# A change to a kernel

A Trainium2 kernel in Tile. Each change is traced through the code before it is run; then its result is given, and at the end why.

## The inputs

From the reference program:

~~~python
D_MODEL = 1024
BATCH = 1
SEQ = 256
DEPTH = 1
HEAD_DIM = 64
N_HEADS_A = D_MODEL // (2 * HEAD_DIM)
N_HEADS_B = D_MODEL // (2 * HEAD_DIM)
WIDTH_A = N_HEADS_A * HEAD_DIM
WIDTH_B = N_HEADS_B * HEAD_DIM
MIX_WIDTH = WIDTH_A + WIDTH_B
N_IDX_HEADS = 8
IDX_DIM = 64
TOPK_MAX = 256
D_FF = 2816
N_BUCKETS = 32
MAX_DISTANCE = 128
SPARSE_BLOCK = 32
SB_BLOCK = 128
N_SUBLAYERS = 3
N_MOD = 3 * N_SUBLAYERS
EPS = 1e-6
IN_SIZES = [WIDTH_A, WIDTH_A, WIDTH_A, N_IDX_HEADS * IDX_DIM, IDX_DIM, N_IDX_HEADS,
            WIDTH_B, WIDTH_B, WIDTH_B]
IN_COLS = sum(IN_SIZES)
IN_SPLITS = list(np.cumsum(IN_SIZES)[:-1])
DEPTH_2 = 2
N_A = DEPTH_2 // 2
N_B = DEPTH_2 - N_A
DIFF_HEADS = 8
DIFF_HEAD_DIM = 64
DIFF_V_DIM = 2 * DIFF_HEAD_DIM
DIFF_QK_WIDTH = DIFF_HEADS * 2 * DIFF_HEAD_DIM
DIFF_V_WIDTH = DIFF_HEADS * DIFF_V_DIM
MLA_HEADS = 8
MLA_NOPE = 128
MLA_ROPE = 64
MLA_V = 128
Q_LORA = 384
KV_LORA = 256
D_FF_2 = 4 * D_MODEL
ROPE_THETA = 10000.0
SUBLN_EPS = 1e-5
def setup_inputs(seed=0):
    out = dict(first_inputs(seed))
    for name, value in second_inputs(seed + 1).items():
        if name != "x":
            out[name + "_2"] = value
    return out
def setup_inputs(seed=0):
    import zlib
    import numpy as np
    out = dict(_drawn_inputs(seed))
    spreads = {}
    factors = {'g_out_b': 3.159,
     'attn_norm_g_2': 3.169,
     'lambda_q2_2': 8.0,
     'lambda_k2_2': 6.884,
     'subln_g_2': 4.569,
     'kv_in_norm_g_2': 8.0,
     'kv_norm_g_2': 8.0,
     'q_norm_g_2': 8.0,
     'mlp_norm_g_2': 2.743,
     'final_norm_g_2': 7.879,
     'lambda_q1_2': 6.194,
     'lambda_k1_2': 3.055}
    for name, (base, spread) in spreads.items():
        noise = np.random.default_rng([zlib.crc32(name.encode()), seed]).standard_normal(out[name].shape)
        drawn = base * np.exp(spread * noise) if base else spread * noise
        out[name] = __import__('jax').numpy.asarray(drawn.astype(out[name].dtype))
    for name, factor in factors.items():
        out[name] = (out[name] * factor).astype(out[name].dtype)
    return out
~~~

## The kernel

This version passes the check below. Parts that the changes do not touch are left out, as marked.

~~~python
import math
from contextlib import ExitStack
import numpy as np
import concourse.bass as bass
import concourse.tile as tile
from concourse import mybir
from concourse._compat import with_exitstack
F32 = mybir.dt.float32
F32R = mybir.dt.float32r
BF16 = mybir.dt.bfloat16
AF = mybir.ActivationFunctionType
ALU = mybir.AluOpType
PSUM = bass.MemoryType.PSUM
DRAM = bass.MemoryType.DRAM
P = 128
S = 256
D = 1024
KD = D // P
NFF = 2816 // P
NFF2 = 4096 // P
NEG = -1.0e30
TAKEN = -3.0e38
TOPK = 64
EPS = 1e-6
SUBLN_EPS = 1e-5
LAMBDA_INIT = 0.8 - 0.6 * math.exp(-0.0)
WI_SCALE = 512.0 ** -0.5
MLA_SCALE = 192.0 ** -0.5
BIASW = 384
NR = 7
NW = 10
AHEAD = NR - 2
RAWC = 1024
GRP = 4
M0 = 7
C_C = 0
C_GPRE = 8
C_GOUTA = 32
C_GOUTB = 36
C_ATT = 40
C_MLP = 56
C_KVIN = 72
C_KV = 80
C_QN = 82
C_SUB = 85
C_KIDX = 86
C_BADA = 87
NCOLS = 160
K_ID = 0
K_CM = 128
K_SM = 256
K_L = 384
K_ROPE = 512
NCONST = 768
def ffn_seq(M, start, grp):
    ops, d = [], 0
    for m in range(start, M):
        ops.append(("up", m))
        for _ in range(2 if m > start or not start else 0):
            if d < min(m, M - grp):
                ops.append(("dn", d))
                d += 1
    while d < M - grp:
        ops.append(("dn", d))
        d += 1
    return ops
def plan():
    out = []
    def ffn(f, start, ada):
        ada = list(ada)
        n = 0
        for op, m in ffn_seq(NFF, start, GRP) + [("dn", m) for m in range(NFF - GRP, NFF)]:
            keys = [("g", f, m), ("u", f, m)] if op == "up" else [("d", f, m)]
            for key in keys:
                out.append((key, 1024))
                n += 1
                if ada and n % 2 == 0:
                    out.append((ada.pop(0), 1024))
        assert not ada
    def mlp(l):
        for op, m in ffn_seq(NFF2, 0, GRP) + [("dn", m) for m in range(NFF2 - GRP, NFF2)]:
            out.append((("up" if op == "up" else "dn", l, m), 1024))
    def chunk(j):
        return [("ada", j, k) for k in range(8)]
# ... lines 85 to 129 left out
def stream_offsets():
    off, res = 0, []
    for key, n in plan():
        res.append((key, n, off))
        off += P * n
    return res, off
def pack_stream(a):
# ... lines 137 to 141 left out
    o_qa, o_ka, o_va, o_qi, o_ki, _, o_qb, o_kb, o_vb = offs[:9]
    def ktiles(w):
        return w.reshape(w.shape[0] // P, P, w.shape[1]).transpose(1, 0, 2)
    def piece(key):
# ... lines 146 to 150 left out
        elif n == "s0":
            _, k, q = key
            w = a["w_ffn_up" if q else "w_ffn_gate"][0, 0][P * k:P * k + P, :M0 * P]
        elif n == "ada":
            _, j, k = key
            w = a["w_ada"][0][P * k:P * k + P, 1024 * j:1024 * j + 1024]
        elif n in ("g", "u"):
            w = a["w_ffn_gate" if n == "g" else "w_ffn_up"][0, key[1]][:, P * key[2]:P * key[2] + P]
        elif n == "d":
            w = a["w_ffn_down"][0, key[1]][P * key[2]:P * key[2] + P]
# ... lines 161 to 187 left out
        elif n in ("uqr", "uqn"):
            w = a["w_uq_2"][0].reshape(384, 8, 192)
            if n == "uqr":
                w = w[:, :, 128:].reshape(384, 512)
                w = w[:256] if key[1] == 0 else w[256:]
            else:
                w = w[:, 2 * key[1]:2 * key[1] + 2, :128]
                w = w.reshape(3, P, 2, P).transpose(2, 0, 1, 3).reshape(768, P)
        elif n in ("ukvv", "ukn"):
            w = a["w_ukv_2"].reshape(256, 8, 256)
            if n == "ukvv":
                w = w[:, :, 128:].reshape(256, 1024)[P * key[1]:P * key[1] + P]
            else:
                w = w[:, 4 * key[1]:4 * key[1] + 4, :128]
                w = w.reshape(2, P, 4, P).transpose(2, 0, 1, 3).reshape(1024, P)
# ... lines 203 to 210 left out
def pack_cols(a):
    def col(v):
        return v.reshape(-1, P).T
    out = np.zeros((P, NCOLS), np.float32)
    kidx = a["g_kidx"].reshape(64)
    for o, v in ((C_C, a["c"]), (C_GPRE, a["g_pre"]), (C_GOUTA, a["g_out_a"]), (C_GOUTB, a["g_out_b"]),
                 (C_ATT, a["attn_norm_g_2"]), (C_MLP, a["mlp_norm_g_2"]), (C_KVIN, a["kv_in_norm_g_2"]),
                 (C_KV, a["kv_norm_g_2"]), (C_QN, a["q_norm_g_2"]), (C_SUB, a["subln_g_2"]),
                 (C_KIDX, np.concatenate([kidx, kidx])), (C_BADA, a["b_ada"])):
        v = col(np.ascontiguousarray(v))
        out[:, o:o + v.shape[1]] = v
    return out
# ... lines 223 to 237 left out
def pack_onehot():
    u = np.arange(BIASW)
    n = np.maximum(255 - u, 0)
    nf = np.maximum(n, 1).astype(np.float32)
    large = 16 + (np.log(nf / np.float32(16)) / np.float32(math.log(8.0)) * np.float32(16)).astype(np.int32)
    b = np.where(n < 16, n, np.minimum(large, 31))
    return (np.arange(32)[:, None] == b[None, :]).astype(np.float32)
@with_exitstack
def model_kernel(ctx, tc, x, stream, cols, const, rows, bada, relb, onehot, out):
    nc = tc.nc
    act, dve, pool, pe = nc.scalar, nc.vector, nc.gpsimd, nc.tensor
    cp = ctx.enter_context(tc.tile_pool(name="cp", bufs=1))
    rawp = ctx.enter_context(tc.tile_pool(name="rawp", bufs=4))
    whp = ctx.enter_context(tc.tile_pool(name="whp", bufs=NR))
    wlp = ctx.enter_context(tc.tile_pool(name="wlp", bufs=NR))
    bigp = ctx.enter_context(tc.tile_pool(name="bigp", bufs=6))
    wk = ctx.enter_context(tc.tile_pool(name="wk", bufs=2))
    sm = ctx.enter_context(tc.tile_pool(name="sm", bufs=24))
    dp = ctx.enter_context(tc.tile_pool(name="dp", bufs=1, space=DRAM))
    accp = ctx.enter_context(tc.tile_pool(name="accp", bufs=4, space=PSUM))
    mmp = ctx.enter_context(tc.tile_pool(name="mmp", bufs=4, space=PSUM))
    ctx.enter_context(tc.manual_schedule())
    def big(dt, name):
        return bigp.tile([P, 8, S], dt, tag="big", name=name)
    def w1k(name):
        return wk.tile([P, D], F32, tag="w1k", name=name, bufs=5)
    def w512(name):
        return wk.tile([P, 512], F32, tag="w512", name=name, bufs=NW)
    def w256(name):
        return wk.tile([P, S], F32, tag="w256", name=name, bufs=8)
    def w128(name):
        return wk.tile([P, P], F32, tag="w128", name=name, bufs=4)
    def fhl():
        fh = wk.tile([P, S], F32R, tag="fh", name="fh", bufs=GRP + 1)
        fl = wk.tile([P, S], F32R, tag="fl", name="fl", bufs=GRP + 1)
        return fh, fl
    def junk(n):
        return wk.tile([P, 512], BF16, tag="junk", name="junk", bufs=1)[:, 0:n]
    def small(n=1):
        return sm.tile([P, 8], F32, tag="sm", name="sm")[:, 0:n]
    def abank():
        return accp.tile([P, 512], F32, tag="acc", name="acc")
    def bank():
        return mmp.tile([P, 512], F32, tag="mm", name="mm")
    def new_n():
        return big(F32R, "nh"), big(F32R, "nl")
    def new_acc():
        return [[abank() for _ in range(2)] for _ in range(2)]
    def tk(t):
        return slice(t * P, (t + 1) * P)
    cl = cp.tile([P, NCOLS], F32, name="cl")
    nc.sync.dma_start(cl, cols)
    h = [cp.tile([P, D], F32, name=f"h{t}") for t in range(2)]
    nc.sync.dma_start(h[0], x[tk(0), :])
    kc = cp.tile([P, NCONST], F32, name="kc")
    nc.scalar.dma_start(kc, const)
    nc.scalar.dma_start(h[1], x[tk(1), :])
    lamin = cp.tile([P, S], F32, name="lamin")
# ... lines 296 to 299 left out
    ones = cp.tile([P, P], F32, name="ones")
    pool.memset(ones, 1.0)
    nones = cp.tile([P, P], F32, name="nones")
    pool.memset(nones, -1.0)
    nhalf = cp.tile([P, 4], F32, name="nhalf")
    pool.memset(nhalf, -0.5)
    identb = cp.tile([P, P], BF16, name="identb")
    cmaskb = cp.tile([P, P], BF16, name="cmaskb")
    smaskb = cp.tile([P, P], BF16, name="smaskb")
    items, _ = stream_offsets()
    st = {"i": 0, "w": 0, "rel": 0, "lo": "dve"}
    tiles = {}
    ada_acc = {}
    ada_end = {}
    bg = []
    def load(key, n, off):
        raw = w1k("raw0") if key[0] == "ad0" else rawp.tile([P, RAWC], F32, tag="raw", name="raw")
        nc.sync.dma_start(raw[:, 0:n], stream[off:off + P * n].rearrange("(p w) -> p w", p=P))
        return raw[:, 0:n]
    def ada_item(key, raw):
        if key[0] == "ad0":
# ... lines 321 to 323 left out
            for j in range(4):
# ... lines 325 to 327 left out
                if q == 0 and j < 2:
                    dve.tensor_scalar(a, r, c, None, op0=ALU.mult)
                else:
                    dve.scalar_tensor_tensor(a, r, c, a, op0=ALU.mult, op1=ALU.add)
            return
        _, j, k = key
# ... lines 334 to 336 left out
        if k == 0:
            dve.tensor_scalar(a, raw, sc[:, 0:1], None, op0=ALU.mult)
        else:
            dve.scalar_tensor_tensor(a, raw, sc[:, k:k + 1], a, op0=ALU.mult, op1=ALU.add)
        if k == 7:
            bg.append(ada_end[j](j, a))
    def pump_one():
        key, n, off = items[st["i"]]
        raw = load(key, n, off)
        st["i"] += 1
        if key[0] in ("ada", "ad0"):
            ada_item(key, raw)
            return
        wh = whp.tile([P, RAWC], F32R, tag="wh", name="wh")
        wl = wlp.tile([P, RAWC], F32R, tag="wl", name="wl")
        act.activation(wh[:, 0:n], raw, AF.Copy)
        if st["lo"] == "pool" or (st["lo"] == "alt" and st["w"] % 2):
            for c in (slice(0, n // 2), slice(n // 2, n)):
                pool.tensor_tensor(wl[:, c], raw[:, c], wh[:, c].bitcast(F32), op=ALU.subtract)
        else:
            dve.tensor_tensor(wl[:, 0:n], raw, wh[:, 0:n].bitcast(F32), op=ALU.subtract)
        st["w"] += 1
        tiles[key] = (wh, wl)
    def pump(ahead=AHEAD):
        while st["i"] < len(items):
            if items[st["i"]][0][0] not in ("ada", "ad0") and st["w"] >= st["rel"] + ahead:
                break
            pump_one()
    def weights(*key):
        while key not in tiles:
            pump_one()
        return tiles[key]
    pending = []
    def tick(rate=2):
        for g in list(bg):
            if next(g, StopIteration) is StopIteration:
                bg.remove(g)
        while pending and rate and pending[0][0]():
            g = pending.pop(0)[1]
            next(g)
            bg.append(g)
            rate -= 1
        pump()
    def begin(g):
        if next(g, StopIteration) is not StopIteration:
            bg.append(g)
    def done(rate=2):
        st["rel"] += 1
        tick(rate)
    def mm(o, l, r, start=False):
        pe.matmul(o, l, r, start=start, stop=True, skip_group_check=True)
    def mode_a(o, w, c0, n, k, first):
        (wh, wl), (nh, nl) = w, n
        mm(o, wh[:, c0:c0 + P], nh[:, k, :], start=first)
        mm(o, wh[:, c0:c0 + P], nl[:, k, :])
        mm(o, wl[:, c0:c0 + P], nh[:, k, :])
    def mode_b(os, xh, xl, w, c0, N, first):
        wh, wl = w
        for j, o in enumerate(os):
            mm(o, xh, wh[:, c0 + j * N:c0 + j * N + N], start=first)
        for j, o in enumerate(os):
            mm(o, xh, wl[:, c0 + j * N:c0 + j * N + N])
        for j, o in enumerate(os):
            mm(o, xl, wh[:, c0 + j * N:c0 + j * N + N])
    def down(acc, x_, w, first):
        for t in range(2):
            mode_b(acc[t], x_[0][:, tk(t)], x_[1][:, tk(t)], w, 0, 512, first)
    class Tail:
        def __init__(self, acc, ws, xs, first=False):
            self.acc, self.ws, self.xs, self.first = acc, ws, xs, first
            pump(NR)
        def go(self, t, nn, part=None):
            for j in (range(len(self.ws)) if part is None else part):
                x_ = self.xs[j]
                wh, wl = self.ws[j]
                c = slice(512 * nn, 512 * nn + 512)
                o = self.acc[t][nn]
                mm(o, x_[0][:, tk(t)], wh[:, c], start=self.first and j == 0)
                mm(o, x_[0][:, tk(t)], wl[:, c])
                mm(o, x_[1][:, tk(t)], wh[:, c])
                if t == 1 and nn == 1:
                    st["rel"] += 1
    def rsqrt(o, v):
        pool.tensor_tensor(o, v, nhalf[:, 0:v.shape[-1]], op=ALU.pow)
    def square_sum(p_, n, acc_, scale=None):
        act.activation(junk(p_.shape[-1]), p_, AF.Square, scale=1.0 / math.sqrt(n) if scale is None else scale,
                       accum_out=acc_)
    def inv_rms(ss, eps=EPS):
        v = small()
        if ss.shape[-1] == 2:
            dve.tensor_scalar(v, ss[:, 0:1], ss[:, 1:2], eps, op0=ALU.add, op1=ALU.add)
        else:
            dve.tensor_scalar(v, ss, eps, None, op0=ALU.add)
        r = small()
        rsqrt(r, v)
        return r
    def rms_of(parts, n, eps=EPS):
        ss = small(len(parts))
        for i, p_ in enumerate(parts):
            square_sum(p_, n, ss[:, i:i + 1])
        return inv_rms(ss, eps)
    def half(t, i):
        return h[t][:, i * 512:(i + 1) * 512]
    def transposes(src, n):
        tp = bank()
        for j in range(n):
            pe.transpose(tp[:, j * P:(j + 1) * P], src[:, j * P:(j + 1) * P], ident)
        return tp
    def gsplit(dh, dl, tp, g):
        act.activation(dh, tp, AF.Copy, scale=g)
        dve.scalar_tensor_tensor(dl, tp, g, dh.bitcast(F32), op0=ALU.mult, op1=ALU.subtract)
    def gsplits(dh, dl, tp, gcol):
        nb = dh.shape[1]
        for j in range(nb):
            act.activation(dh[:, j, :], tp[:, j * P:(j + 1) * P], AF.Copy, scale=cl[:, gcol + j:gcol + j + 1])
        for j in range(nb):
            dve.scalar_tensor_tensor(dl[:, j, :], tp[:, j * P:(j + 1) * P], cl[:, gcol + j:gcol + j + 1],
                                     dh[:, j, :].bitcast(F32), op0=ALU.mult, op1=ALU.subtract)
    def mod(i, hf, tp, on_act):
        y2 = w512("y2").rearrange("p (a b) -> p a b", a=4)
        for j in range(4):
            k = 4 * hf + j
            a, b = ac_a[:, i, k:k + 1], ac_b[:, i, k:k + 1]
            if on_act:
                act.activation(y2[:, j, :], tp[:, j * P:(j + 1) * P], AF.Identity, scale=a, bias=b)
            else:
                dve.tensor_scalar(y2[:, j, :], tp[:, j * P:(j + 1) * P], a, b, op0=ALU.mult, op1=ALU.add)
        return y2
    def evac_gain(n, t, hf, tp, gcol):
        gsplits(n[0][:, 4 * hf:4 * hf + 4, tk(t)], n[1][:, 4 * hf:4 * hf + 4, tk(t)], tp, gcol + 4 * hf)
    class Post:
        def __init__(self, acc, G, t):
            self.acc, self.G, self.t = acc[t], G, t
            self.ss, self.u = small(2), [None, None]
        def a(self, nn):
            square_sum(self.acc[nn], D, self.ss[:, nn:nn + 1])
            self.u[nn] = w512("u")
            dve.tensor_tensor(self.u[nn], self.acc[nn], self.G[:, nn * 512:(nn + 1) * 512], op=ALU.mult)
        def b(self):
            self.r = inv_rms(self.ss)
        def c(self, nn):
            hs = half(self.t, nn)
            dve.scalar_tensor_tensor(hs, self.u[nn], self.r, hs, op0=ALU.mult, op1=ALU.add)
    class Pre1:
        def __init__(self, i, n, t):
            self.i, self.n, self.t, self.ss = i, n, t, small(2)
            self.y, self.tp = [None, None], [None, None]
        def stat(self, hf):
            square_sum(half(self.t, hf), D, self.ss[:, hf:hf + 1])
        def r_(self):
            self.r = inv_rms(self.ss)
        def yy(self, hf):
            self.y[hf] = w512("y")
            dve.tensor_scalar(self.y[hf], half(self.t, hf), self.r, None, op0=ALU.mult)
        def T(self, hf):
            self.tp[hf] = transposes(self.y[hf], 4)
        def M(self):
            self.y2 = [mod(self.i, hf, self.tp[hf], hf == 1) for hf in range(2)]
        def E(self, hf):
            dh, dl = (x_[:, 4 * hf:4 * hf + 4, tk(self.t)] for x_ in self.n)
            act.activation(dh, self.y2[hf], AF.Copy)
            dve.tensor_tensor(dl, self.y2[hf], dh.bitcast(F32), op=ALU.subtract)
    def enter_block1(tail, acc, G, i, n, mid):
        p0, p1 = Post(acc, G, 0), Post(acc, G, 1)
        q0, q1 = Pre1(i, n, 0), Pre1(i, n, 1)
        tail.go(0, 0)
        p0.a(0)
        tail.go(0, 1)
        p0.a(1)
        p0.b()
        p0.c(0)
        q0.stat(0)
        p0.c(1)
        q0.stat(1)
        q0.r_()
        tail.go(1, 0)
        p1.a(0)
        q0.yy(0)
        q0.yy(1)
        tail.go(1, 1)
        q0.T(0)
        q0.T(1)
        q0.M()
        q0.E(0)
        p1.a(1)
        p1.b()
        q0.E(1)
        p1.c(0)
        q1.stat(0)
        p1.c(1)
        q1.stat(1)
        q1.r_()
        mid()
        q1.yy(0)
        q1.yy(1)
        q1.T(0)
        q1.T(1)
        q1.M()
        q1.E(0)
        q1.E(1)
    def enter_block2(tail, add, pres, first, whole=False):
        def T(t, hf):
            return transposes(half(t, hf), 4)
        def E(t, hf, tp):
            for n, g in pres:
                evac_gain(n, t, hf, tp, g)
        tail.go(0, 0)
        add(0, 0)
        tail.go(0, 1)
        if whole:
            add(0, 1)
            tail.go(1, 0)
            add(1, 0)
            tps = [T(0, 0), T(0, 1)]
            E(0, 0, tps[0])
            E(0, 1, tps[1])
            tail.go(1, 1)
            add(1, 1)
            for f in first:
                f()
            for hf in range(2):
                E(1, hf, T(1, hf))
            return
        tp = T(0, 0)
        E(0, 0, tp)
        add(0, 1)
        tail.go(1, 0)
        tp = T(0, 1)
        E(0, 1, tp)
        add(1, 0)
        n = len(tail.ws)
        tail.go(1, 1, range(n // 2))
        tp = T(1, 0)
        tail.go(1, 1, range(n // 2, n))
        E(1, 0, tp)
        add(1, 1)
        first[0]()
        tp = T(1, 1)
        E(1, 1, tp)
        for f in first[1:]:
            f()
    sc = cp.tile([P, 8], F32, name="sc")
    act.activation(sc, cl[:, C_C:C_C + 8], AF.Silu)
    ac_a = cp.tile([P, 3, 8], F32, name="ac_a")
    ac_b = cp.tile([P, 3, 8], F32, name="ac_b")
    bp1 = cp.tile([P, 72], F32, name="bp1")
    G = {}
    def ada_columns(j, a):
        yield
        ps = bank()
        for k in range(8):
            mm(ps[:, 2 * k:2 * k + 1], a[:, k * P:(k + 1) * P], ones[:, 0:1], start=(k == 0))
        v = ps.rearrange("p (k two) -> p k two", two=2)[:, 0:8, 0]
        i, sh = j // 3, j % 3 == 0
        if sh:
            dve.tensor_tensor(ac_b[:, i, :], v, cl[:, C_BADA + 8 * j:C_BADA + 8 * j + 8], op=ALU.add)
        else:
            tmp = small(8)
            dve.tensor_tensor(tmp, v, bp1[:, 8 * j:8 * j + 8], op=ALU.add)
            dve.tensor_tensor(ac_a[:, i, :], tmp, cl[:, C_GPRE + 8 * i:C_GPRE + 8 * i + 8], op=ALU.mult)
    def ada_gate(j, a):
        i = j // 3
        gp = w1k("gp")
        nc.sync.dma_start(gp, rows[:, 1024 * i:1024 * i + 1024].broadcast_to([P, 1024]))
        br = w1k("br")
        nc.sync.dma_start(br[0:1, :], bada[j:j + 1, :])
        yield
        pool.tensor_tensor(a[0:1, :], a[0:1, :], br[0:1, :], op=ALU.add)
        for _ in range(4):
            yield
        g = wk.tile([P, D], F32, tag="G", name="G", bufs=1)
        for n in range(2):
            c = slice(n * 512, (n + 1) * 512)
            ps = bank()
            mm(ps, ones, a[:, c], start=True)
            dve.scalar_tensor_tensor(g[:, c], ps, 1.0 if i == 1 else 0.5, gp[:, c], op0=ALU.mult, op1=ALU.mult)
        G[i] = g
    for j in (3, 4, 6, 7):
        ada_end[j] = ada_columns
    for j in (2, 5, 8):
        ada_end[j] = ada_gate
    def swiglu(ps, fh, fl):
        sg = w256("sg")
        act.activation(sg, ps[:, 0:S], AF.Silu)
        dve.tensor_tensor(sg, sg, ps[:, S:2 * S], op=ALU.mult)
        def split():
            act.activation(fh, sg, AF.Copy)
            dve.tensor_tensor(fl, sg, fh.bitcast(F32), op=ALU.subtract)
        return split
    def ffn_steps(f, n, start, F, acc, ps0=None):
        for op, m in ffn_seq(NFF, start, GRP):
            if op == "up":
                ps = ps0 if m == start and ps0 is not None else bank()
                for c, name in ((0, "g"), (S, "u")):
                    w = weights(name, f, m)
                    for k in range(8):
                        mode_a(ps[:, c:c + S], w, k * P, n, k, k == 0 and c == 0)
                    if c:
                        F[m] = fhl()
                        sp = swiglu(ps, *F[m])
                        done()
                        sp()
                    else:
                        done()
            else:
                down(acc, F[m], weights("d", f, m), m == 0)
                done()
        last = range(NFF - GRP, NFF)
        return Tail(acc, [weights("d", f, m) for m in last], [F[m] for m in last])
    def start_ffn():
        n = new_n()
        yT = big(F32, "yT")
        dve.tensor_scalar(bp1, cl[:, C_BADA:C_BADA + 72], 1.0, None, op0=ALU.add)
        rs = [rms_of([half(t, 0), half(t, 1)], D) for t in range(2)]
        for t in range(2):
            for hf in range(2):
                y = w512("y")
                dve.tensor_scalar(y, half(t, hf), rs[t], None, op0=ALU.mult)
                tp = transposes(y, 4)
                act.activation(yT[:, 4 * hf:4 * hf + 4, tk(t)], tp.rearrange("p (a b) -> p a b", a=4), AF.Copy)
            pump_one()
        for d, s_ in ((identb, ident), (cmaskb, cmask), (smaskb, kc[:, K_SM:K_SM + P])):
            pool.tensor_copy(d, s_)
        acc = [abank() for _ in range(4)] + [bank() for _ in range(M0 - 4)]
        red = [None]
        def reduce_():
            ps = red[0] = bank()
            for i in range(2):
                a = ada_acc["a"][i]
                mm(ps[:, 0:1], a[:, 0:P], ones[:, 0:1], start=(i == 0))
                mm(ps[:, 2:3], a[:, P:2 * P], ones[:, 0:1])
        def modulated(k):
            ps = red[0]
            dve.tensor_tensor(ac_b[:, 0, k:k + 1], ps[:, 0:1], cl[:, C_BADA + k:C_BADA + k + 1], op=ALU.add)
            dve.scalar_tensor_tensor(ac_a[:, 0, k:k + 1], ps[:, 2:3], bp1[:, 8 + k:9 + k], cl[:, C_GPRE + k:C_GPRE + k + 1],
                                     op0=ALU.add, op1=ALU.mult)
            y2 = w256("y2")
            act.activation(y2, yT[:, k, :], AF.Identity, scale=ac_a[:, 0, k:k + 1], bias=ac_b[:, 0, k:k + 1])
            act.activation(n[0][:, k, :], y2, AF.Copy)
            dve.tensor_tensor(n[1][:, k, :], y2, n[0][:, k, :].bitcast(F32), op=ALU.subtract)
        def first(k, q):
            w = weights("s0", k, q)
            for m in range(M0):
                mode_a(acc[m][:, q * S:q * S + S], w, m * P, n, k, k == 0 and q == 0)
            st["rel"] += 1
        def pump_s(lo):
            st["lo"] = lo
            pump_one()
        reduce_()
        modulated(0)
        pump_s("pool")
        for k in range(8):
            if k < 7:
# ... lines 690 to 692 left out
            if k < 7:
                pump_s("pool")
            first(k, 0)
            if k < 7:
                reduce_()
                modulated(k + 1)
            else:
                st["lo"] = "alt"
                pump_one()
                pump_one()
            first(k, 1)
        Fh, Fl = big(F32R, "Fh"), big(F32R, "Fl")
        F = {m: (Fh[:, m, :], Fl[:, m, :]) for m in range(M0)}
        ps = bank()
        for m in list(range(4, M0)) + list(range(4)):
            swiglu(acc[m], *F[m])()
            if st["w"] < st["rel"] + AHEAD:
                pump_one()
        return n, F, ps
    def mlp(l, tail, add, next_rr):
        n = new_n()
        F = {}
        first_ps = [bank() for _ in range(0)]
        def up(m, ps, ks, w):
            for k in ks:
                mode_a(ps[:, 0:S], w, k * P, n, k, k == 0)
        def relu2(m, ps):
            F[m] = fhl()
            rl, ff = w256("rl"), w256("ff")
            act.activation(rl, ps[:, 0:S], AF.Relu)
            dve.tensor_tensor(ff, rl, rl, op=ALU.mult)
            def split():
                act.activation(F[m][0], ff, AF.Copy)
                dve.tensor_tensor(F[m][1], ff, F[m][0].bitcast(F32), op=ALU.subtract)
            return split
        pb = {}
        def chunk(m, ks):
            if m not in pb:
                pb[m] = bank()
            up(m, pb[m], ks, weights("up", l, m))
# ... lines 733 to 739 left out
        rr = []
        for t in range(2):
            r = rms_of([half(t, 0), half(t, 1)], D)
            r2 = cp.tile([P, 1], F32, name=f"r2_{l}_{t}")
            dve.tensor_tensor(r2, r, r, op=ALU.mult)
            rr.append(r2)
        acc = new_acc()
        for op, m in ffn_seq(NFF2, 0, GRP):
            if op == "up":
                if m < 2:
                    continue
                ps = bank()
                up(m, ps, range(8), weights("up", l, m))
                sp = relu2(m, ps)
                done()
                sp()
            else:
                down(acc, F[m], weights("dn", l, m), m == 0)
                done()
        last = range(NFF2 - GRP, NFF2)
        tail = Tail(acc, [weights("dn", l, m) for m in last], [F[m] for m in last])
        def add_out(t, nn):
            hs = half(t, nn)
            dve.scalar_tensor_tensor(hs, acc[t][nn], rr[t], hs, op0=ALU.mult, op1=ALU.add)
        return tail, add_out
    rb = cp.tile([32, 8], F32, name="rb")
    nc.gpsimd.dma_start(rb, relb)
    oh = w512("oh")[0:32, 0:BIASW]
    nc.gpsimd.dma_start(oh, onehot)
    def position_bias(biasT):
        for _ in range(12):
            yield
        ps = bank()
        mm(ps[0:8, 0:BIASW], rb, oh, start=True)
        v = w512("biasv")[0:8, 0:BIASW]
        dve.tensor_copy(v, ps[0:8, 0:BIASW])
        scr = dp.tile([8, P, BIASW], F32, name="scr")
        nc.gpsimd.dma_start(scr, v.unsqueeze(1).broadcast_to([8, P, BIASW]))
        for _ in range(6):
            yield
        flat = scr.rearrange("h p u -> h (p u)")[:, 127:127 + P * (BIASW - 1)]
        nc.gpsimd.dma_start(biasT, flat.rearrange("h (p u) -> p h u", u=BIASW - 1)[:, :, 0:S])
    def proj_b(ps, name, n, q, N, per, ts, rel=True):
        w = weights(*name, q)
        for t in ts:
            for kk in range(per):
                k = per * q + kk
                mode_b([ps[t][:, 0:N]], n[0][:, k, tk(t)], n[1][:, k, tk(t)], w, N * kk, N, k == 0)
    BLK = ((1, 0, S), (0, S, P))
    def mixers(tail, acc0, biasT):
        n = new_n()
        nh, nl = n
        A, B = [None, None], [None, None]
        def kiva(k, t):
            w = weights("kiva", k)
            if A[t] is None:
                A[t], B[t] = abank(), abank()
            mode_b([A[t][:, 0:292], B[t][:, 0:292]], nh[:, k, tk(t)], nl[:, k, tk(t)], w, 0, 292, k == 0)
        G5 = 7
        def mid():
            for k in range(G5):
                kiva(k, 0)
        enter_block1(tail, acc0, G[0], 1, n, mid)
        act.preload_act_table_set("natural_log_exp_and_others")
        st["lo"] = "alt"
        for k in range(G5):
            kiva(k, 1)
            done()
        for k in range(G5, 8):
            kiva(k, 0)
            kiva(k, 1)
            done()
        va = w1k("va").rearrange("p (a b) -> p a b", a=2)
        flags = {}
        kiT = cp.tile([P, S], F32, name="kiT")
        wis = [cp.tile([P, 8], F32, name=f"wi{t}") for t in range(2)]
        def keys():
            kd = []
            rs = [rms_of([A[t][:, 0:64]], 64) for t in range(2)]
            for t in range(2):
                dve.tensor_scalar(wis[t], A[t][:, 64:72], WI_SCALE, None, op0=ALU.mult)
                act.activation(va[:, t, 0:220], A[t][:, 72:292], AF.Copy)
                kt = w128("kt")
                for j in range(2):
                    dve.tensor_scalar(kt[:, 64 * j:64 * j + 64], A[t][:, 0:64], rs[t], None, op0=ALU.mult)
                kd.append(kt)
            for t in range(2):
                act.activation(va[:, t, 220:512], B[t][:, 0:292], AF.Copy)
            yield
            tp = bank()
            for t in range(2):
                pe.transpose(tp[:, tk(t)], kd[t], ident)
            act.activation(kiT, tp[:, 0:S], AF.Copy, scale=cl[:, C_KIDX:C_KIDX + 1])
        begin(keys())
        qiT = w1k("qiT").rearrange("p (a b) -> p a b", a=4)
        z = [w256("z0"), w256("z1")]
        dve.memset(z[1][:, 0:P], 0.0)
        dve.tensor_copy(z[0][:, 0:P], cmask)
        dve.tensor_copy(z[1][:, P:S], cmask)
        selb = [cp.tile([P, S], BF16, name=f"selb{t}") for t in range(2)]
        def scores(m):
            rls = []
            for j in range(2):
                pr = slice(64 * j, 64 * j + 64)
                ps = bank()
                for t, c0, W in BLK:
                    mm(ps[:, c0:c0 + W], qiT[pr, m, tk(t)], kiT[pr, 0:W], start=(t == 1))
                rl = w512("rl")
                act.activation(rl[:, 0:3 * P], ps[:, 0:3 * P], AF.Relu)
                rls.append(rl)
            for j in range(2):
                for t, c0, W in BLK:
                    dve.scalar_tensor_tensor(z[t][:, 0:W], rls[j][:, c0:c0 + W], wis[t][:, 2 * m + j:2 * m + j + 1],
                                             z[t][:, 0:W], op0=ALU.mult, op1=ALU.add)
            if m == 3:
                bg.append(topk())
            return
            yield
        def topk():
            st["lo"] = "pool"
            for i in range(TOPK // 8):
                m8 = [small(8) for _ in range(2)]
                for t in (1, 0):
                    W = P * (t + 1)
                    dve.max(m8[t], z[t][:, 0:W])
                for t in (1, 0):
                    W = P * (t + 1)
                    dve.match_replace(out=z[t][:, 0:W], in_to_replace=m8[t], in_values=z[t][:, 0:W], imm_value=TAKEN)
                if i % 2:
                    yield
            st["lo"] = "alt"
            for t in (1, 0):
                W = P * (t + 1)
# ... lines 873 to 878 left out
        for m in range(4):
            ps = abank()
            w = weights("qi", m)
            for k in range(8):
                mode_a(ps[:, 0:S], w, k * P, n, k, k == 0)
            act.activation(qiT[:, m, :], ps[:, 0:S], AF.Copy)
            done()
            bg.append(scores(m))
        oa = w1k("oa")
        n_done = {"a": 0}
        def mix_out(parts, gcol, d):
            rs = [rms_of(parts[t], 512) for t in range(2)]
            ys = []
            for t in range(2):
# ... lines 893 to 897 left out
                ys.append(y)
            yield
            for t in range(2):
                tp = transposes(ys[t], 4)
                gsplits(d[:, 0:4, tk(t)], d[:, 4:8, tk(t)], tp, gcol)
            flags[gcol] = True
        def dsa_pair(m):
# ... lines 905 to 907 left out
            for j in range(2):
# ... lines 909 to 916 left out
                for t, c0, W in BLK:
                    c = slice(c0, c0 + W)
                    dve.tensor_tensor_reduce(out=s[:, c], in0=ps[:, c], in1=biasT[:, hd, S - W:S], scale=1.0,
                                             scalar=-3.0e38, op0=ALU.add, op1=ALU.max, accum_out=mx[:, t:t + 1])
                dve.tensor_scalar(nm, mx, -1.0, None, op0=ALU.mult)
# ... lines 922 to 925 left out
                es.append(s)
            yield
            pTs = []
            for j in range(2):
                tp = transposes(es[j], 3)
                pT = w512("pT")
                act.activation(pT[:, 0:3 * P], tp[:, 0:3 * P], AF.Copy)
                pTs.append(pT)
            yield
            op = bank()
            for j in range(2):
# ... lines 937 to 951 left out
        def sb_pair(m):
# ... lines 953 to 963 left out
            for j in range(2):
                na, sp = w512("na")[:, 0:3 * P], w512("sp")
                act.activation(na, zs[j][:, 0:3 * P], AF.Abs)
                act.activation(na, na, AF.Exp, scale=-1.0)
                act.activation(na, na, AF.Ln, bias=1.0)
                dve.scalar_tensor_tensor(sp[:, 0:3 * P], zs[j][:, 0:3 * P], 0.0, na, op0=ALU.max, op1=ALU.add)
                sps.append(sp)
            yield
            for j in range(2):
                ps, sp, hd = zs[j], sps[j], 2 * m + j
# ... lines 974 to 981 left out
        def qk_proj(a, b, m):
            ps = abank()
            qk = w512("qk").rearrange("p (a b) -> p a b", a=2)
            for j, name in enumerate((a, b)):
                w = weights(name, m)
                for k in range(8):
                    mode_a(ps[:, j * S:(j + 1) * S], w, k * P, n, k, k == 0 and j == 0)
                if j:
                    act.activation(qk[:, 0, :], ps[:, 0:S], AF.Copy, scale=0.125)
                    act.activation(qk[:, 1, :], ps[:, S:2 * S], AF.Copy)
                    flags[a, m] = qk
                done(1)
# ... lines 994 to 1003 left out
        for q in range(4):
            proj_b(ps, ("vb",), n, q, 512, 2, (0, 1))
            if q == 3:
                for t in range(2):
                    act.activation(vb[:, t, :], ps[t], AF.Copy)
            done()
        acc = new_acc()
# ... lines 1011 to 1032 left out
        ws = [weights("wout", 4 + k) for k in range(4)]
        st["lo"] = "dve"
        return Tail(acc, ws, [(db[:, k, :], db[:, 4 + k, :]) for k in range(4)]), acc
    def rope_tabs(t, r, name):
        cs = cp.tile([P, 2, 64], F32, name=name)
        dve.tensor_scalar(cs.rearrange("p a b -> p (a b)"), kc[:, K_ROPE + P * t:K_ROPE + P * t + P], r, None,
                          op0=ALU.mult)
        return cs
    def rope(o, ps, nh_, cs):
        t1 = w512("t1")[:, 0:64 * nh_].rearrange("p (a b) -> p a b", b=64)
        t2 = w512("t2")[:, 0:64 * nh_].rearrange("p (a b) -> p a b", b=64)
        src = ps.rearrange("p (a b) -> p a b", b=64)
        dve.tensor_tensor(t1, src, cs[:, 0:1, :].broadcast_to([P, nh_, 64]), op=ALU.mult)
        for a, b in ((0, 32), (32, 0)):
            dve.tensor_tensor(t2[:, :, a:a + 32], src[:, :, b:b + 32], cs[:, 1:2, a:a + 32].broadcast_to([P, nh_, 32]),
                              op=ALU.mult)
        pool.tensor_tensor(o.rearrange("p (a b) -> p a b", b=64), t1, t2, op=ALU.add)
    def softmax_rows(s, ps, rsum):
        nm = small()
        dve.tensor_reduce(nm, ps, axis=mybir.AxisListType.X, op=ALU.max, negate=True)
        act.activation(s, ps, AF.Exp, bias=nm, accum_out=rsum)
    nlam = cp.tile([P, 1], F32, name="nlam")
    def lambdas():
        jk = w128("ljk")[:, 0:64]
        d, e = small(2), small(2)
        for i in range(2):
            dve.tensor_tensor_reduce(out=jk, in0=lamin[:, 128 * i:128 * i + 64], in1=lamin[:, 128 * i + 64:128 * i + 128],
                                     scale=1.0, scalar=0.0, op0=ALU.mult, op1=ALU.add, accum_out=d[:, i:i + 1])
        act.activation(e, d, AF.Exp)
        dve.scalar_tensor_tensor(nlam, e[:, 1:2], -LAMBDA_INIT, e[:, 0:1], op0=ALU.add, op1=ALU.subtract)
    def diff_attention(tail, add):
        n = new_n()
        ps0 = [None, None]
        def t0_pieces(qs):
            if ps0[0] is None:
                ps0[0] = abank()
            for q in qs:
                proj_b(ps0, ("dqk", 0), n, q, 512, 2, (0,))
        enter_block2(tail, add, [(n, C_ATT)], [lambda: t0_pieces((0,)), lambda: t0_pieces((1, 2, 3))],
                     whole=True)
        ps0[1] = abank()
        st["lo"] = "alt"
        rr, tabs = [], []
        for t in range(2):
            rr.append(rms_of([half(t, 0), half(t, 1)], D))
            tabs.append(rope_tabs(t, rr[t], f"ropa{t}"))
        rk = [cp.tile([P, 1], F32, name=f"rd{t}") for t in range(2)]
# ... lines 1080 to 1086 left out
        def qk_finish(j, ps):
            QK = w1k("QK").rearrange("p (a b) -> p a b", a=4)
            ros = []
            for t in range(2):
                ro = w512("ro")
                rope(ro, ps[t], 8, tabs[t])
                ros.append(ro)
            yield
            for t in range(2):
                tp = transposes(ros[t], 4).rearrange("p (a b) -> p a b", a=4)
                act.activation(QK[:, 0:2, tk(t)], tp[:, 0:2, :], AF.Copy, scale=0.125)
                act.activation(QK[:, 2:4, tk(t)], tp[:, 2:4, :], AF.Copy)
            QKs[j] = QK
        def head(hd):
# ... lines 1101 to 1103 left out
            for j in range(2):
# ... lines 1105 to 1112 left out
                e.append(s)
            yield
            sums = [None, None]
            for t, c0, W in BLK:
# ... lines 1117 to 1123 left out
            aT = w512("aT3")
            act.activation(aT[:, 0:3 * P], tp[:, 0:3 * P], AF.Copy)
            yield
            while ("v", hd // 4) not in flags:
                yield
            op = bank()
            ec = slice(hd * P, (hd + 1) * P)
# ... lines 1131 to 1136 left out
            for t in range(2):
                square_sum(op[:, tk(t)], 128, ss[:, t:t + 1], scale=rsm[:, t:t + 1])
            dve.tensor_scalar(va_, ss, SUBLN_EPS, None, op0=ALU.add)
            rsqrt(r, va_)
            ys = []
            for t in range(2):
# ... lines 1143 to 1146 left out
                ys.append(y)
            yield
            tp = bank()
            for t in range(2):
# ... lines 1151 to 1160 left out
        for part in ("v0", "qk1", "qk2", "v1", "qk3"):
            j = int(part[-1])
            ps = [abank() for _ in range(2)]
            for q in range(4):
                proj_b(ps, ("d" + part[:-1], j), n, q, 512, 2, (0, 1))
                if q == 3:
                    if part[0] == "v":
                        for t in range(2):
                            act.activation(v[:, t, 512 * j:512 * j + 512], ps[t], AF.Copy, scale=rk[t])
                        flags["v", j] = True
                    else:
                        bg.append(qk_finish(j, ps))
                done(1)
        return attention_out("woa", oT, flags)
    def head_lazy(f, hd):
        g = f(hd)
        yield from g
    def attention_out(name, oT, flags):
        acc = new_acc()
# ... lines 1180 to 1184 left out
        while ("o", 7) not in flags:
            tick(1)
        st["lo"] = "dve"
        tail = Tail(acc, [weights(name, k) for k in range(4, 8)], [(oT[0][:, k, :], oT[1][:, k, :]) for k in range(4, 8)])
        def add(t, nn):
            hs = half(t, nn)
            dve.tensor_tensor(hs, acc[t][nn], hs, op=ALU.add)
        return tail, add
    def latent_attention(tail, add):
        n2, n1 = new_n(), new_n()
        kps = [None, None]
        def t0_pieces(qs):
            if kps[0] is None:
                kps[0] = abank()
            for q in qs:
                proj_b(kps, ("wdkv",), n2, q, 320, 2, (0,))
        enter_block2(tail, add, [(n2, C_KVIN), (n1, C_ATT + 8)],
                     [lambda: t0_pieces((0,)), lambda: t0_pieces((1, 2, 3))])
        kps[1] = abank()
        st["lo"] = "alt"
        rr, tabs = [], []
        for t in range(2):
            rr.append(cp.tile([P, 1], F32, name=f"rm{t}"))
            dve.tensor_copy(rr[t], rms_of([half(t, 0), half(t, 1)], D))
            tabs.append(rope_tabs(t, rr[t], f"ropb{t}"))
        flags = {}
        krT = cp.tile([P, S], F32, name="krT")
        def lora(ps, nb, gcol, name, extra=None):
# ... lines 1213 to 1216 left out
            for t in range(2):
                c = w512("c")[:, 0:nb * P]
                act.activation(c, ps[t][:, 0:nb * P], AF.Copy, scale=rr[t])
                cs.append(c)
            rs = [rms_of([cs[t]], nb * P) for t in range(2)]
            for t in range(2):
                dve.tensor_scalar(cs[t], cs[t], rs[t], None, op0=ALU.mult)
            yield
            if extra:
                extra[1]()
# ... lines 1227 to 1231 left out
        def kr_a():
            for t in range(2):
                kr = w128("kr")
                rope(kr[:, 0:64], kps[t][:, 256:320], 1, tabs[t])
                pool.tensor_copy(kr[:, 64:128], kr[:, 0:64])
                krs.append(kr)
        def kr_b():
            tp = bank()
            for t in range(2):
                pe.transpose(tp[:, tk(t)], krs[t], ident)
            act.activation(krT, tp[:, 0:S], AF.Copy)
        for q in range(4):
            proj_b(kps, ("wdkv",), n2, q, 320, 2, (1,))
# ... lines 1245 to 1258 left out
        for k in range(2):
            down(vps, (ckv[0][:, k, :], ckv[1][:, k, :]), weights("ukvv", k), k == 0)
            if k == 1:
                for t in range(2):
                    for j in range(2):
                        act.activation(v[:, t, j * 512:(j + 1) * 512], vps[t][j], AF.Copy)
            done()
        knT = big(F32, "knT")
        def k_nope(q):
            w = weights("ukn", q)
            for i in range(2):
                ps = abank()
                for j in range(2):
                    for k in range(2):
                        mode_a(ps[:, j * S:(j + 1) * S], w, (2 * (2 * i + j) + k) * P, ckv, k, k == 0 and j == 0)
                hd = 4 * q + 2 * i
                act.activation(knT[:, hd:hd + 2, :], ps.rearrange("p (a b) -> p a b", a=2), AF.Copy)
            flags["kn", q] = True
            done(1)
# ... lines 1278 to 1285 left out
        def q_rope():
            ros = []
            for t in range(2):
                ro = w512("ro")
                rope(ro, ps[t], 8, tq[t])
                ros.append(ro)
            yield
            for t in range(2):
                tp = transposes(ros[t], 4)
                act.activation(qrT[:, :, tk(t)], tp.rearrange("p (a b) -> p a b", a=4), AF.Copy, scale=MLA_SCALE)
            flags["qr"] = True
        for i in range(2):
# ... lines 1298 to 1305 left out
        def head(hd):
# ... lines 1307 to 1315 left out
            for t, c0, W in BLK:
                softmax_rows(s[:, c0:c0 + W], lg[:, c0:c0 + W], su[:, t:t + 1])
            yield
            tp = transposes(s, 3)
            aT = w512("aT3")
            act.activation(aT[:, 0:3 * P], tp[:, 0:3 * P], AF.Copy)
            rs = small(2)
            dve.reciprocal(rs, su)
            yield
            op = bank()
            ec = slice(hd * P, (hd + 1) * P)
# ... lines 1327 to 1330 left out
            for t in range(2):
                y = w128("ym")
                dve.tensor_scalar(y, op[:, tk(t)], rs[:, t:t + 1], None, op0=ALU.mult)
                ys.append(y)
            yield
            tp = bank()
            for t in range(2):
                pe.transpose(tp[:, tk(t)], ys[t], ident)
            act.activation(oT[0][:, hd, :], tp[:, 0:S], AF.Copy)
            dve.tensor_tensor(oT[1][:, hd, :], tp[:, 0:S], oT[0][:, hd, :].bitcast(F32), op=ALU.subtract)
            flags["o", hd] = True
        for hd in range(8):
            pending.append((lambda hd=hd: "qr" in flags and ("qn", hd // 2) in flags and ("kn", hd // 4) in flags,
                            head_lazy(head, hd)))
        def q_nope(q):
            w = weights("uqn", q)
            p_ = abank()
            for j in range(2):
                for k in range(3):
                    mode_a(p_[:, j * S:(j + 1) * S], w, (3 * j + k) * P, cq, k, k == 0 and j == 0)
            act.activation(qnT[:, 2 * q:2 * q + 2, :], p_.rearrange("p (a b) -> p a b", a=2), AF.Copy, scale=MLA_SCALE)
            flags["qn", q] = True
            done(2)
# ... lines 1354 to 1370 left out
    p = [Post(acc, G[2], t) for t in range(2)]
    def add_post(t, nn):
        p[t].a(nn)
        if nn == 1:
            p[t].b()
            p[t].c(0)
            p[t].c(1)
# ... lines 1378 to 1383 left out
    for t in range(2):
        ss = small(2)
        for nn in range(2):
            tail.go(t, nn)
            add(t, nn)
            square_sum(half(t, nn), D, ss[:, nn:nn + 1])
        r = inv_rms(ss)
        for nn in range(2):
            o = w512("fo")
            c = slice(nn * 512, (nn + 1) * 512)
            dve.scalar_tensor_tensor(o, half(t, nn), r, fg[:, c], op0=ALU.mult, op1=ALU.mult)
            nc.sync.dma_start(out[tk(t), c], o)
def kernel(**inputs):
# ... lines 1397 to 1413 left out
    args = [nc.dram_tensor(k, v.shape, mybir.dt.from_np(v.dtype), kind="ExternalInput").ap() for k, v in arrays.items()]
    args.append(nc.dram_tensor("out_0_dram", (S, D), F32, kind="ExternalOutput").ap())
# ... lines 1416 to 1420 left out
~~~

## The check

Each version is built for the chip and then run in the instruction-level simulator with its race detector on. The run must end, and the outputs must be finite and agree with the reference within bounds. A version can fail by a data race, a semaphore race, a deadlock, NaN or inf, wrong values, a read of memory that it has not written, or a refusal by the build. The simulator fills memory that was never written with NaN and refuses most reads of bytes that still belong to an earlier tile. Tile gives a tile its slot at its first write; tiles of one tag take their slots in the order in which the code first writes them, while other ready work may be reordered; a deadlock over slots is found when the kernel is built. The race detector takes semaphore waits and drains, with what follows from them, as order. Queue order serves between TensorE's matmuls and transposes, except in the row-tile case below; on another engine it does not order a compute instruction's write after an earlier compute instruction's read, whatever the distance. It also counts as data races, when nothing orders them, two engines on one PSUM bank and 32-partition quadrant, reads included; two matmuls from different row tiles of one tiling mode into one bank and quadrant; and two Pool instructions in which different Q7 cores both read or both write the same 16 partitions, the cores being counted from each operand's start partition. A wait on an engine's compute instruction covers its earlier compute instructions. Most reads of SBUF or PSUM bytes last written under another tensor's name are refused, padding included.

## Change 1, to the kernel above

~~~diff
--- before.py
+++ after.py
@@ -582,7 +582,8 @@
     bp1 = cp.tile([P, 72], F32, name="bp1")
     G = {}
     def ada_columns(j, a):
-        yield
+        for _ in range(5):
+            yield
         ps = bank()
         for k in range(8):
             mm(ps[:, 2 * k:2 * k + 1], a[:, k * P:(k + 1) * P], ones[:, 0:1], start=(k == 0))
~~~

### Trace

1. The diff has one hunk. In `ada_columns`, `yield` becomes `for _ in range(5): yield`. The matmuls into `bank()` (tag "mm"), the reads of the accumulator `a`, and the writes of `ac_b[:, i, :]` and `ac_a[:, i, :]` now come later in the code's order. No shape, pool or index changes.

2. How many resumptions does the body need? `tick` calls `next(g, StopIteration)` once per generator. Before the change, the first call stops at the `yield` and the second runs the body. After it, calls 1 to 5 stop at the five yields and call 6 runs the body. `ada_gate` already has this length, one `yield` plus `for _ in range(4)`: its write of `G[i]` also comes at call 6.

3. Who reads the results? `ada_end` gives `ada_columns` j = 3, 4, 6, 7. With `i, sh = j // 3, j % 3 == 0`, j = 3 writes `ac_b[:, 1, :]` and j = 4 writes `ac_a[:, 1, :]`. The first reader is `mod(self.i, hf, ...)` in `q0.M()`, inside `enter_block1(tail, acc0, G[0], 1, n, mid)`. The i = 0 columns come from `modulated`, so they give no data to i = 1.

4. Where are j = 2, 3, 4 loaded? Part of `plan` is left out, so the list passed to the first `ffn` is not seen. Its size can be bounded. `ffn_seq(22, 7, 4)` gives 15 ups, two weights each, and 18 downs; four tail downs follow. That is 30 + 18 + 4 = 52 weights, hence 26 places for ada items. Three chunks of 8 are 24 items and fit the `assert not ada`; all three are needed at the entry to block 1. If they all sit there, the last item follows weight n = 48.

5. When is that item processed? The 16 "s0" weights raise `st["w"]` by 16, and 16 calls of `first` raise `st["rel"]` by 16, so the two bases agree. `pump` loads weight n when 16 + n - 1 < 16 + r + 5, where r counts dones of this FFN, so r >= n - 5. For n = 48 this is r = 43. As a check, n = 6 loads at r = 1 and n = 25 at r = 20. Within `tick`, generators advance before `pump()`, so `bg.append(ada_end[j](j, a))` at tick 43 gets no call in that tick.

6. How many calls remain? `ffn_steps` has 30 + 18 = 48 dones. Ticks 44, 45, 46, 47 and 48 give calls 1 to 5. The old body ran at tick 45; the new one is suspended at its fifth yield after tick 48. `Tail.__init__` calls `pump(NR)`, which advances no generator.

7. Might the last chunk be the gate instead? Then the passing version would also have made only five calls before `G[0]` is evaluated, and a gate needs six; the dictionary entry would be missing. Under this layout a column chunk, j = 3 or 4, must therefore be last.

8. Does anything tick inside `enter_block1` before `q0.M()`? The sequence is `tail.go(0, ...)`, `p0.a`, `p0.b`, `p0.c`, `q0.stat`, `q0.r_`, `tail.go(1, ...)`, `p1.a`, `q0.yy`, `q0.T`, then `q0.M()`. `Tail.go` raises `st["rel"]` directly and never calls `done`. Even `mid()` comes later and only calls `kiva`. The sixth call comes at the first `done()` of the kiva loop, after every `mod` of block 1.

9. Can dependency tracking put the late write ahead of the read? No: `mod` is traced before the writing instruction exists, so the pair becomes a read followed by a write. `ac_a` and `ac_b` are `cp` tiles whose only earlier writes are in `[:, 0, k:k + 1]`. The i = 1 bytes are unwritten at the read.

10. Does holding `a` longer close a slot cycle first? Its allocation in `ada_item` is left out, so that tag cannot be settled. `ps = bank()` is allocated when the body resumes, and its matmuls and readers follow without another yield; that part holds no bank across the delay. For j = 6, 7 the layout is left out too.

11. The weight of evidence is the tick count: five calls available, six required. It depends on the inferred placement of the three chunks and on no tick in the left-out main lines, but not on a timing race. The forecast is a read of never-written i = 1 modulation columns by `mod`.

Verdict before the run: it reads memory that it has not written, or goes out of bounds (chance of passing: 10 in 100).

### Result

The version read memory that it had not written, or went out of bounds.

~~~text
RuntimeError: Attempt to read data for sbuf tensor ac_a_107 (id: 18) accessed memory that's uninitialized
~~~

## Why change 1 failed

Another version passed the same check. Against the failing version (the hunks that bear on the fault; 4 others are left out):

~~~diff
--- before.py
+++ after.py
@@ -582,7 +591,7 @@
     bp1 = cp.tile([P, 72], F32, name="bp1")
     G = {}
     def ada_columns(j, a):
-        for _ in range(5):
+        for _ in range(4 if j == 3 else 2):
             yield
         ps = bank()
         for k in range(8):
~~~

`ac_a[:, 1, :]` is written by one statement, in the j = 4 `ada_columns` body (i = 1, `sh` false). `q0.M()` in `enter_block1` reads it through `mod(self.i, hf, ...)` with i = 1. Five yields put that body at a generator's sixth call instead of its second.

Only `tick` advances the `ada_columns` generators, and it does so before `pump()`. The FFN has 15 × 2 + 18 = 48 `done` calls. If chunks 2, 3 and 4 fill its first 24 ada places, which the left-out part of `plan` would have to show, the last item follows weight 48. It is then appended at tick 43, and ticks 44 to 48 give five calls. `Tail` and `mid` call no `tick`, so `mod` is traced before the column's only write. The message names `ac_a`, which on this layout makes j = 4 the late chunk; it gives no slice, and j = 7 writes `ac_a` too, in `[:, 2, :]`.

In the repair `for _ in range(4 if j == 3 else 2):` gives j = 4 its body at call 3, tick 46 on that count. This cures the fault, since the write precedes the read again. The passing kernel was protected by its single `yield` (call 2, tick 45).

The rule is in the check: never-written memory reads as NaN or is refused. By the code, a chip (not run) would be harmed too: `mod` would scale by whatever bytes were there.

The trace in hindsight. Steps 6 and 8 decided it: five calls available, six needed, and no `tick` before `q0.M()`.

Step 9 is false in "The i = 1 bytes are unwritten at the read", said of both `ac_a` and `ac_b`, and in allowing `ac_b` no earlier write than `[:, 0, k:k + 1]`. Under the trace's own layout of three chunks of 8, the middle chunk ends after weight 32, is appended at tick 27 and runs its sixth call at tick 33. So only the last chunk's column is missing, and the message names `ac_a`.

Steps 4 to 7 rest on the left-out part of `plan`; step 7's choice between j = 3 and j = 4 was open, and under that layout the message, which names `ac_a`, settles it as j = 4. The slot doubt of step 10 did not come first.

To carry over. When yields are added to a generator that writes a tile, count the ticks left between its last input and the first traced reader; if the body needs more calls than that, the read is traced before the write, and for Tile's dependency tracking the pair becomes a read followed by a write.
